# A change to a kernel

A Trainium2 kernel in raw Bass. Each change is traced through the code before it is run; then its result is given, and at the end why.

## The inputs

From the reference program:

~~~python
D_MODEL = 1024
BATCH = 1
SEQ = 256
DEPTH = 2
HEAD_DIM = 64
BLOCK = 128
A_Q_HEADS = 8
A_KV_HEADS = 2
A_WINDOW = 128
B_Q_HEADS = 8
B_KV_HEADS = 2
CMP_LEN = 32
CMP_STRIDE = 16
CMP_HIDDEN = 128
SLC_LEN = 64
N_SLC = 16
N_LOCAL_SLC = 2
B_WINDOW = 512
D_FF = 2816
CONV_WIDTH = 3
ROPE_THETA = 10000.0
EPS = 1e-6
TINY = 1e-30
A_WIDTH = A_Q_HEADS * HEAD_DIM
A_KV_WIDTH = A_KV_HEADS * HEAD_DIM
B_WIDTH = B_Q_HEADS * HEAD_DIM
B_KV_WIDTH = B_KV_HEADS * HEAD_DIM
N_NSA_GATES = 3 * B_Q_HEADS
IN_SIZES = (A_WIDTH, A_KV_WIDTH, A_KV_WIDTH,
            B_WIDTH, B_KV_WIDTH, B_KV_WIDTH, B_KV_WIDTH, B_KV_WIDTH, B_KV_WIDTH, B_KV_WIDTH,
            N_NSA_GATES, D_MODEL, D_MODEL)
IN_COLS = sum(IN_SIZES)
MIX_WIDTH = D_MODEL
ATTN_HEADS = 8
ATTN_HEAD_DIM = 64
ATTN_DIM = ATTN_HEADS * ATTN_HEAD_DIM
CONV_DIM = D_MODEL // 4
POOL_WINDOWS = (2, 4, 8, 16)
N_POOL_GROUPS = len(POOL_WINDOWS)
POOL_DIM = D_MODEL // 4
POOL_GD = POOL_DIM // N_POOL_GROUPS
Q_BLOCK = 128
def setup_inputs(seed=0):
    out = dict(first_inputs(seed))
    for name, value in second_inputs(seed + 1).items():
        if name != "x":
            out[name + "_2"] = value
    return out
def setup_inputs(seed=0):
    import zlib
    import numpy as np
    out = dict(_drawn_inputs(seed))
    spreads = {}
    factors = {'cmp_b1': 4.194, 'ffn_conv_b': 3.927, 'pool_scale_2': 4.378}
    for name, (base, spread) in spreads.items():
        noise = np.random.default_rng([zlib.crc32(name.encode()), seed]).standard_normal(out[name].shape)
        drawn = base * np.exp(spread * noise) if base else spread * noise
        out[name] = __import__('jax').numpy.asarray(drawn.astype(out[name].dtype))
    for name, factor in factors.items():
        out[name] = (out[name] * factor).astype(out[name].dtype)
    return out
~~~

## The kernel

This version passes the check below. Parts that the changes do not touch are left out, as marked.

~~~python
from contextlib import ExitStack
import numpy as np
import concourse.bass as bass
from concourse import mybir
F32 = mybir.dt.float32
F32R = mybir.dt.float32r
I32 = mybir.dt.int32
ALU = mybir.AluOpType
ACT = mybir.ActivationFunctionType
AX_X = mybir.AxisListType.X
ds = bass.ds
P = 128
S = 256
D = 1024
KD = D // P
DEPTH = 2
FF = 2816
KF = FF // P
HD = 64
# ... lines 20 to 22 left out
SCALE = HD ** -0.5
# ... lines 24 to 28 left out
HALF = 512
TWO_PI = 2.0 * np.pi
PI_A = 6.28125
PI_B = float(np.float32(np.round((TWO_PI - PI_A) * 2.0 ** 20) / 2.0 ** 20))
# ... lines 33 to 38 stand in the diff
for _k, _w in CONST.items():
    CONST_AT[_k] = (_n, _w)
    _n += _w
CONST_COLS = _n
def host_constants():
    c = np.zeros((P, CONST_COLS), np.float32)
    def put(name, a):
        at, w = CONST_AT[name]
        c[:, at:at + w] = np.asarray(a, np.float32).reshape(P, w)
    i = np.arange(P)
    put("ident", np.eye(P))
# ... lines 50 to 69 left out
RINGP = 5
class Plan:
# ... lines 72 to 82 left out
    def token_major(self, groups, skew):
        n, c0, base = len(groups), self.chunks, self.passes
        def done(i, th):
            return base + i + 1 + (skew if th and i >= n - skew else 0)
        for i, (_, ks) in enumerate(groups):
            self.size.append(len(ks) * HALF)
            self.free.append(("pass", done(i, 1)))
        self.chunks += n
        self.passes += n + skew
        return dict(c=c0, groups=groups, skew=skew, late=n - skew < n // 2, half=(done(n // 2 - 1, 0), done(n // 2 - 1, 1)),
                    last=(done(n - 1, 0), done(n - 1, 1)))
# ... lines 94 to 97 left out
        return self.token_major([(dh, list(range(x, y))) for dh in range(2) for x, y in zip(cuts, cuts[1:])], 3)
    def out(self):
        return self.token_major([(dh, list(range(x, x + 4))) for dh in range(2) for x in (0, 4)], 3)
    def first_block(self):
# ... lines 102 to 108 left out
        p["mix_tile"] = [t for kind, _, _, t in p["branch"] if kind == "mix"]
# ... lines 110 to 112 left out
    def second_block(self):
        p = {"up": [self.up()], "down": [self.down()]}
        p["in"] = [self.wide(2) for _ in range(10)]
        p["out"] = self.out()
        p["up"].append(self.up())
# ... lines 118 to 123 stand in the diff
VALS = [5, 13, 15]
KEYS = [(4, KA), (12, KS), (14, KW)]
UNITS = [(g, qb, hs) for g in range(2) for qb, hs in
         ((0, [4 * g + r for r in range(4)]), (1, [4 * g, 4 * g + 1]), (1, [4 * g + 2, 4 * g + 3]))]
MAPS = [(u, 0) for u in range(6)] + [(u, b) for u in range(6) for b in (1, 2)]
LAST_MAP = list(range(6)) + [7 + 2 * u for u in range(6)]
def build(nc, a, out):
    ctx = ExitStack()
    top = [(nc.sbuf_base + 31) // 32 * 32]
    def sb(name, shape, dt=F32, at=None):
        size = (int(np.prod(shape[1:])) * 4 + 31) // 32 * 32
        if at is None:
            at = top[0]
            top[0] += size
        return nc.alloc_sbuf_tensor_at(name, list(shape), dt, offset=at), at, at + size
# ... lines 139 to 141 left out
    hsA = sb("hsA", [P, KD, 2 * S], F32R)[0]
    hsB, hsB_at, hsB_end = sb("hsB", [P, KD, 2 * S], F32R)
# ... lines 144 to 147 left out
    low, low_at, _ = sb("low", [P, 4, S])
    ns = sb("ns", [P, 2, 8])[0]
    cq, cq_at, _ = sb("cq", [P, 2, S])
# ... lines 151 to 154 left out
    nones = sb("nones", [P, P])[0]
    col = sb("col", [P, 2])[0]
    vecT = sb("vecT", [P, 20])[0]
# ... lines 158 to 170 left out
    VC = sb("VC", [16, 2, HD], at=cq_at)[0]
    H = sb("H", [P, 2, D], at=hsB_at)[0]
    GS = sb("GS", [48, 2 * S], at=hsB_at)[0]
    RH = sb("RH", [P, 2, 16, 60], F32R, at=hsB_at + 8192)[0]
    wg = sb("wg", [P, DEPTH, KD, 24], at=hsB_at + 8192)[0]
    HC = sb("HC", [P, 2, 30], at=hsB_at + 8192 + 7680)[0]
# ... lines 177 to 183 stand in the diff
        assert w[0] <= ws_end, (name, w[0], ws_end)
        return h
    U1 = ws("U1", [P, 16, S])
    QR = ws("QR", [P, 4, S])
    KSW = ws("KSW", [P, 3, S])
    rows_at = w[0]
    PB = ws("PB", [P, RINGP, 512])
    PC = sb("PC", [P, 2, 8, 16], at=w[0])[0]
    PT = ws("PT", [P, 2, 512])
    SGE = ws("SGE", [P, 6, S])
    w[0] = ws_at
    SG = ws("SG", [P, 4, S])
    TA = ws("TA", [P, 4, S])
    MX = ws("MX", [P, 2, S])
    MS = ws("MS", [P, KD, 2 * S], F32R)
# ... lines 199 to 207 stand in the diff
    ones = sb("ones", [1, P], at=ws_at + 4 * D)[0]
    w[0] = rows_at
    rows = ws("rows", [P, 6, P])
    posi = ws("posi", [P, S], I32)
    ang = ws("ang", [P, 6, S])
    assert top[0] <= nc.sbuf_usable_end, (top[0], nc.sbuf_usable_end)
    PCT = U1[0:16, 8:16, :].rearrange("p (n j) t -> p n (j t)", n=4)
    bank = [ctx.enter_context(nc.psum_tensor(f"bank{n}", [P, 512], F32)) for n in range(8)]
    def C(name):
        at, n = CONST_AT[name]
        return const[:, at:at + n]
    ident = C("ident")
    B1, PSC, CV2 = 0, 4, 8
    def sem(name):
        return ctx.enter_context(nc.semaphore(name))
    landed = [sem(f"landed{n}") for n in range(RAW)]
    whi_ready, wlo_ready = sem("whi_ready"), sem("wlo_ready")
    rows_in, params_in, wg_in, consts_in, ident_in, masks_in = sem("rows_in"), sem("params_in"), sem("wg_in"), sem("consts_in"), sem("ident_in"), sem("masks_in")
    x_in, g1_in, g2_in = [sem("x_in0"), sem("x_in1")], sem("g1_in"), sem("g2_in")
    cleared, angles_ready, tables_ready, params_ready = sem("cleared"), sem("angles_ready"), sem("tables_ready"), sem("params_ready")
    rows_t, rows_out, out_done = sem("rows_t"), sem("rows_out"), sem("out_done")
    act_seq, dve_seq, pool_seq = sem("act_seq"), sem("dve_seq"), sem("pool_seq")
    sum_ready, low_ready, tile_out, pass_done = sem("sum_ready"), sem("low_ready"), sem("tile_out"), sem("pass_done")
    ss_ready, bias_ready, r_ready = sem("ss_ready"), sem("bias_ready"), sem("r_ready")
    yg_ready, x_ready, h_ready, ht_ready = sem("yg_ready"), sem("x_ready"), sem("h_ready"), sem("ht_ready")
    hi_ready, hs_ready = sem("hi_ready"), sem("hs_ready")
    wg_hi, wg_split, gates_part, gates_copied = sem("wg_hi"), sem("wg_split"), sem("gates_part"), sem("gates_copied")
    cur_ready, gain_ready = sem("cur_ready"), sem("gain_ready")
    gates_sum, gates_ready = sem("gates_sum"), sem("gates_ready")
    swap_ready, swap_used = sem("swap_ready"), sem("swap_used")
    cosmul_ready, rope_done, kswap_done = sem("cosmul_ready"), sem("rope_done"), sem("kswap_done")
    vt_ready, vt_out = sem("vt_ready"), sem("vt_out")
    cmp_in, cmp_hi, cmp_rhs, cmp_hid = sem("cmp_in"), sem("cmp_hi"), sem("cmp_rhs"), sem("cmp_hid")
    cmp_kv, cmp_kv_out = sem("cmp_kv"), sem("cmp_kv_out")
    cmp_z, cmp_x, cmp_e, cmp_p = sem("cmp_z"), sem("cmp_x"), sem("cmp_e"), sem("cmp_p")
    cmp_t, cmp_t_out = sem("cmp_t"), sem("cmp_t_out")
    scores_ready, nmax_ready, exp_ready, inv_ready = sem("scores_ready"), sem("nmax_ready"), sem("exp_ready"), sem("inv_ready")
    probs_ready, pt_ready, pt_out, pv_done = sem("probs_ready"), sem("pt_ready"), sem("pt_out"), sem("pv_done")
# ... lines 246 to 252 stand in the diff
    sc_ready, pool_in, pool_sum = sem("sc_ready"), sem("pool_in"), sem("pool_sum")
    block = ctx.enter_context(nc.Block())
    def parts(c):
# ... lines 256 to 299 left out
        return bank[EXTRA[t] if t in EXTRA else PLACED.get(t, t % 4)]
# ... lines 301 to 311 left out
    def z_bank(h):
        return bank[(4, 5, 2, 3)[h % 4]]
    class Seq:
        def __init__(self, eng, s):
            self.eng, self.s, self.n = eng, s, 0
        def link(self, ins):
            self.n += 1
            ins.then_inc(self.s, 1)
            self.eng.wait_ge(self.s, self.n)
    @block.sync
    def _(sp):
# ... lines 323 to 341 left out
        def panel(c, w_, c0):
            v = w_[:, c0:c0 + 256].rearrange("(k p) n -> p k n", p=P)
            d = raw[:, c % RAW, :].rearrange("p (k n) -> p k n", n=256)
            load(c, [(d[:, x:x + 4], v[:, x:x + 4]) for x in (0, 4)])
# ... lines 346 to 350 left out
        def token_major(stage, w_):
            for i, (dh, ks) in enumerate(stage["groups"]):
                c, n = stage["c"] + i, len(ks)
                v = w_[ks[0] * P:(ks[0] + n) * P, half(dh)].rearrange("(k p) n -> p k n", p=P)
                d = raw[:, c % RAW, 0:n * HALF].rearrange("p (k n) -> p k n", n=HALF)
                load(c, [(d[:, x:y], v[:, x:y]) for x, y in ((0, n // 2), (n // 2, n))])
        at = CONST_AT["mask_cmp"][0]
# ... lines 358 to 360 left out
        for L, p in enumerate(PLAN.one):
# ... lines 362 to 387 left out
            for j, (c, _) in enumerate(p["up"]):
# ... lines 389 to 391 left out
            token_major(p["down"], a["ffn_w_down"][L])
        for L, p in enumerate(PLAN.two):
            n = 2 * DEPTH + 3 * L
            def ffn(f, n_):
                for j, (c, _) in enumerate(p["up"][f]):
                    two(c, [a[nm][L, f, :, j * P:j * P + P] for nm in ("ffn_w_gate_2", "ffn_w_up_2")])
                    if j == 6:
                        gains(n_)
# ... lines 400 to 406 stand in the diff
            ffn(1, n + 3)
        for th in range(2):
            sp.wait_ge(x_ready, x_at(LAST, th, 1))
# ... lines 410 to 412 left out
    def _(act):
        seq = Seq(act, act_seq)
        cut, squares = [0], [0]
        def f(out_, in_, func, **kw):
            if func == ACT.Copy:
                return nc.scalar.activation(out_, in_, func, **kw)
            kw.setdefault("bias", 0.0)
            kw.setdefault("scale", 1.0)
            return nc.scalar.activation(out_, in_, func, **kw)
        def split_to(c, part=1):
            while cut[0] < min(2 * c + part + 1, 2 * PLAN.chunks):
# ... lines 424 to 429 left out
                f(whi[c_ % RING][:, x:y], raw[:, c_ % RAW, x:y], ACT.Copy).then_inc(whi_ready, 1)
        def low_copy(t, n=S, scale=1.0):
            act.wait_ge(sum_ready, t + 1)
            if t in EXTRA:
                act.wait_ge(tile_out, t - 3)
            f(low[:, t % 4, 0:n], tile_bank(t)[:, n:2 * n], ACT.Copy, scale=scale).then_inc(low_ready, 1)
# ... lines 436 to 446 left out
        def rsqrt(n, th, which, factor):
# ... lines 448 to 451 left out
            f(ns[:, th, k + 3:k + 4], ns[:, th, k + 3:k + 4], ACT.Exp, scale=-0.5).then_inc(r_ready, 1)
# ... lines 453 to 471 left out
        def high(n, th):
            for dh in range(2):
                act.wait_ge(ht_ready, h_at(n, th, dh))
                hT = y_bank(th, dh)[:, :].rearrange("p (k t) -> p k t", t=P)
                f(hsA[:, 4 * dh:4 * dh + 4, th * P:th * P + P], hT, ACT.Copy).then_inc(hi_ready, 1)
        def token_major(n, tiles):
            stage = STAGES[n - 1]
            steps = len(stage["groups"])
            for i in range(steps - stage["skew"] + 1):
                split_to(stage["c"] + i + 3)
                if i == min(steps // 2, steps - stage["skew"]):
                    act.preload_act_table_set("natural_log_exp_and_others")
                    act.wait_ge(tile_out, tiles)
                    first_square(n, 0)
                    if not stage["late"]:
                        first_square(n, 1)
            return stage["c"] + steps - stage["skew"] + 4
# ... lines 489 to 505 left out
        for L, p in enumerate(PLAN.one):
            n0, t0 = 2 * L, p["in"][0][1]
            in_cs = [c for c, _ in p["in"]] + [p[k][n][0] for n in range(2) for k in ("early", "cmp")]
            for c in range(12):
# ... lines 510 to 548 left out
                if c in (9, 11):
                    n = c // 2 - 4
                    act.wait_ge(tile_out, p["cmp"][n][1] + 1)
                    f(HC[:, n, :], HC[:, n, :], ACT.Gelu_apprx_tanh,
                      bias=vecT[:, B1 + 2 * L + n:B1 + 2 * L + n + 1]).then_inc(cmp_hid, 1)
# ... lines 554 to 563 left out
            done = len(MAPS) * L
            for i in range(len(MAPS) + SKEW + 3):
# ... lines 566 to 583 left out
                if 0 <= m < len(MAPS):
                    act.wait_ge(pt_ready, done + m + 1)
                    if m >= 2:
                        act.wait_ge(pv_done, done + m - 1)
                    f(PT[:, m % 2, :], bank[6 + m % 2][:, :], ACT.Copy).then_inc(pt_out, 1)
                if i < len(MAPS):
# ... lines 590 to 592 left out
                    s_ = st[:, i % RINGP]
                    act.wait_ge(nmax_ready, done + i + 1)
# ... lines 595 to 602 left out
            def sigmoids(j):
                g_ = gate_place(j)
                for n in range(2):
                    f(g_[:, n, :], g_[:, n, :], ACT.Sigmoid).then_inc(sg_ready, 1)
            for j in range(EARLY):
                if 0 < j < 3:
                    low_copy(p["fill"] + 1 + j)
                if j == 0:
                    act.wait_ge(tile_out, fourth + 2)
                sigmoids(j)
            def mixed_hi(x):
                for m in range(2):
                    j = 2 * x + m
                    act.wait_ge(mix_ready, 8 * L + j + 1)
                    f(MS[:, j, 0:S], MX[:, m, :], ACT.Copy).then_inc(mix_hi, 1)
            for n_, (kind, x, c, t) in enumerate(p["branch"]):
# ... lines 619 to 624 left out
                if kind == "gate":
                    act.wait_ge(tile_out, t + 2)
# ... lines 627 to 633 left out
            for j, (c, t) in enumerate(p["up"]):
# ... lines 635 to 642 left out
                for n in range(2):
                    act.wait_ge(tile_out, t + n + 1)
# ... lines 645 to 647 left out
                    f(CB[:, s, n, :], UB[:, s, n, 2:S + 2], ACT.Identity,
                      scale=convT[:, 2, k:k + 1], bias=convT[:, 3, k:k + 1]).then_inc(c0_ready, 1)
# ... lines 650 to 653 left out
        for L, p in enumerate(PLAN.two):
            n0 = 2 * DEPTH + 3 * L
            def ffn(k, n_):
                hid0 = KF * (DEPTH + 2 * L + k)
                act.preload_act_table_set("silu_and_others")
                for j, (c, t) in enumerate(p["up"][k]):
# ... lines 660 to 662 left out
                    act.wait_ge(tile_out, t + 1)
                    if j >= 2:
                        act.wait_ge(hid_ready, hid0 + j - 1)
                    f(CB[:, j % 2, 0, :], UB[:, j % 2, 0, 2:S + 2], ACT.Silu).then_inc(act_ready, 1)
                    split_to(c + 3, 1)
# ... lines 668 to 673 stand in the diff
                    low_copy(t + k, scale=SCALE if n < 2 else 1.0)
                for q in range(4):
                    if (8 + q) // 2 + 1 == n:
                        act.wait_ge(vt_ready, 3 * DEPTH + 4 * L + q + 1)
# ... lines 678 to 710 stand in the diff
    @block.vector
    def _(dve):
        seq = Seq(dve, dve_seq)
        v = nc.vector
        cut = [0]
        def split_to(c, part=1):
            while cut[0] < min(2 * c + part + 1, 2 * PLAN.chunks):
# ... lines 718 to 721 left out
                v.tensor_tensor(wlo[c_ % RING][:, x:y], raw[:, c_ % RAW, x:y], whi[c_ % RING][:, x:y].bitcast(F32), ALU.subtract)\
                    .then_inc(wlo_ready, 1)
        def tile_sum(t, dst, n=S, scale=1.0):
            b = t % 4
            dve.wait_ge(low_ready, t + 1)
            if scale == 1.0:
                v.tensor_tensor(dst, tile_bank(t)[:, 0:n], low[:, b, 0:n], ALU.add).then_inc(tile_out, 1)
            else:
                v.scalar_tensor_tensor(dst, tile_bank(t)[:, 0:n], scale, low[:, b, 0:n], ALU.mult, ALU.add).then_inc(tile_out, 1)
        def bias(n, th, which, factor):
            dve.wait_ge(ss_ready, ss_at(n, th, 2 * which))
            k = 4 * which
            v.tensor_scalar(ns[:, th, k + 2:k + 3], ns[:, th, k:k + 1], factor / D, factor * EPS, ALU.mult, ALU.add).then_inc(bias_ready, 1)
        def gained(n, th, dh):
            v.tensor_tensor(H[:, th, half(dh)], y_bank(th, dh)[:, :], G1[:, half(dh)], ALU.mult).then_inc(yg_ready, 1)
# ... lines 737 to 743 left out
        def norm(n, next_c):
            for th in range(2):
# ... lines 746 to 749 left out
                for dh in range(2):
                    v.scalar_tensor_tensor(X[:, th, half(dh)], H[:, th, half(dh)], ns[:, th, 3:4], X[:, th, half(dh)],
                                           ALU.mult, ALU.add).then_inc(x_ready, 1)
# ... lines 753 to 764 left out
        def scaled(n, th):
# ... lines 766 to 770 left out
            for dh in range(2):
                v.scalar_tensor_tensor(H[:, th, half(dh)], X[:, th, half(dh)], ns[:, th, 7:8],
                                       G2[:, half(dh)] if n else bank[6 + dh][:, :], ALU.mult, ALU.mult).then_inc(h_ready, 1)
# ... lines 774 to 780 left out
        def token_major(n):
            stage = STAGES[n - 1]
            steps = len(stage["groups"])
            for i in range(steps - stage["skew"] + 1):
                split_to(stage["c"] + i + 3)
                if i == min(steps // 2, steps - stage["skew"]):
                    first_gains(n, (0,) if stage["late"] else (0, 1))
            return stage["c"] + steps - stage["skew"] + 4
# ... lines 789 to 833 left out
        for L, p in enumerate(PLAN.one):
            n0, t0 = 2 * L, p["in"][0][1]
# ... lines 836 to 844 left out
            def cmp_build(n):
# ... lines 846 to 848 left out
                for g in range(2):
                    src = U1[HD * g:HD * g + HD, KCB + n, :].rearrange("p (c l) -> p l c", l=16)
                    for par in range(2):
                        for h in range(2):
                            ins = v.tensor_tensor(
# ... lines 854 to 898 left out
            for qb in range(2):
                for par in range(2):
                    ins = v.tensor_tensor(PC[:, qb, par:8:2, 0:N_CMP], z[par][:, qb, :, 0:N_CMP],
# ... lines 902 to 917 left out
            done = len(MAPS) * L
            for i in range(len(MAPS) + SKEW + 3):
# ... lines 920 to 923 left out
                if i < len(MAPS):
# ... lines 925 to 928 left out
                    s_ = st[:, i % RINGP]
# ... lines 930 to 937 left out
                    if br == 0:
                        seq.link(ins)
                        ins = v.tensor_tensor(s_[:, 2, 0:nh], s_[:, 0, 0:nh], sink[:, L, hd], ALU.add)
                    ins.then_inc(nmax_ready, 1)
                m = i - 1
                if 0 <= m < len(MAPS):
# ... lines 944 to 946 left out
                    s_ = st[:, m % RINGP]
# ... lines 948 to 952 left out
                    v.reciprocal(s_[:, 3, 0:nh], s_[:, 1, 0:nh]).then_inc(inv_ready, 1)
# ... lines 954 to 956 left out
                if m in LAST_MAP:
# ... lines 958 to 960 left out
                    v.tensor_tensor(dst(1), src, dst(0).bitcast(F32), ALU.subtract).then_inc(o_done, 1)
            def mixed_lo(x):
                for m in range(2):
                    j = 2 * x + m
                    dve.wait_ge(mix_hi, 8 * L + j + 1)
                    v.tensor_tensor(MS[:, j, S:2 * S], MX[:, m, :], MS[:, j, 0:S].bitcast(F32), ALU.subtract).then_inc(mix_split, 1)
# ... lines 967 to 991 left out
            dve.wait_ge(ht_ready, h_at(n0 + 1, 1, 1))
            seq.link(v.memset(UB[:, :, :, 0:2], 0.0))
            def conv(j):
                y = CB[:, j % 2]
                for k in (1, 0):
                    for n in range(2):
# ... lines 998 to 1002 left out
                        ins = v.scalar_tensor_tensor(y[:, n, :], UB[:, j % 2, n, k:S + k], convT[:, k, at:at + 1], y[:, n, :],
# ... lines 1004 to 1020 left out
        for L, p in enumerate(PLAN.two):
            n0 = 2 * DEPTH + 3 * L
            def ffn(k, n_):
                hid0 = KF * (DEPTH + 2 * L + k)
                for j, (c, t) in enumerate(p["up"][k]):
                    if j >= 2:
                        dve.wait_ge(hid_ready, hid0 + j - 1)
                    for n in range(2):
                        tile_sum(t + n, UB[:, j % 2, n, 2:S + 2])
                    split_to(c + 3)
                nxt = token_major(n_)
                norm(n_, nxt)
            ffn(0, n0 + 1)
# ... lines 1034 to 1060 stand in the diff
    @block.gpsimd
    def _(pool):
        seq = Seq(pool, pool_seq)
        g_ = nc.gpsimd
        def product(hid0, j, other, t=None):
# ... lines 1066 to 1068 left out
            if t is not None:
                pool.wait_ge(tile_out, t + 2)
# ... lines 1071 to 1074 left out
            g_.tensor_tensor(dst[:, S:2 * S], HB[:, j % 2, :], dst[:, 0:S].bitcast(F32), ALU.subtract).then_inc(hid_ready, 1)
        def pin(dst, src, s_):
            pool.dma_start(dst, src).then_inc(s_, 16)
# ... lines 1078 to 1098 left out
        for L, p in enumerate(PLAN.one):
            t0 = p["in"][0][1]
            for r, t in enumerate(ROPE):
                pool.wait_ge(tile_out, t0 + t + 1)
                if r >= 2:
                    pool.wait_ge(rope_done, 11 * L + r - 1)
                g_.tensor_tensor(cq[:, r % 2, :], U1[:, PLACE[t], :], cosT[:, :], ALU.mult).then_inc(cosmul_ready, 1)
# ... lines 1106 to 1118 left out
            for j in range(KD):
# ... lines 1120 to 1122 left out
                pool.wait_ge(tile_out, p["mix_tile"][q] + mix_order(q).index((m, 1)) + 1)
                g_.tensor_tensor(TA[:, 2 * m, :], TA[:, 2 * m, :], sg[:, 0, :], ALU.mult)
                seq.link(g_.tensor_tensor(TA[:, 2 * m + 1, :], TA[:, 2 * m + 1, :], sg[:, 1, :], ALU.mult))
                if j >= 2:
                    pool.wait_ge(mix_split, 8 * L + j - 1)
                g_.tensor_tensor(MX[:, m, :], TA[:, 2 * m, :], TA[:, 2 * m + 1, :], ALU.add).then_inc(mix_ready, 1)
# ... lines 1129 to 1131 left out
        for L, p in enumerate(PLAN.two):
            def ffn(k):
                for j, (_, t) in enumerate(p["up"][k]):
                    product(KF * (DEPTH + 2 * L + k), j, UB[:, j % 2, 1, 2:S + 2], t)
# ... lines 1136 to 1157 stand in the diff
                for k in range(2 + 2 * n):
                    w_ = 1 << k
                    seq.link(g_.tensor_tensor(PS[:, k + 1, 16:], PS[:, k, 16:], PS[:, k, 16 - w_:16 + S - w_], ALU.add))
                d = PS[:, 0, 16:]
                cnt = C("count").rearrange("p (n c) -> p n c", n=2)
                for hf in range(2):
                    rr = slice(HD * hf, HD * hf + HD)
                    sm = PS[rr, 1 + 2 * n + hf, 16:]
                    seq.link(g_.tensor_scalar(d[rr, :], sm, C("width")[rr, n:n + 1], 1.0, ALU.mult, ALU.mult))
# ... lines 1167 to 1172 stand in the diff
        mm = nc.tensor.matmul
        g32 = dict(skip_group_check=True)
        def chunk_here(c):
            pe.wait_ge(wlo_ready, 2 * c + 2)
        def tile(t, c, ks, beside=None, n=S):
            out_, slot = tile_bank(t), c % RING
            assert t not in EXTRA
            if t >= 4:
                pe.wait_ge(tile_out, t - 3)
            for x, (at, rhs) in enumerate(ks):
                def high():
                    return mm(out_[:, 0:2 * n], whi[slot][:, at:at + P], rhs[:, 0:2 * n], start=x == 0, stop=False, **g32)
# ... lines 1185 to 1212 left out
        def enter(n, chunks, at):
            def both(k, th):
                return hsA[:, k, :].rearrange("p (x t) -> p x t", x=2)[:, :, th * P:th * P + P]
            for c, t in chunks:
                pe.wait_ge(whi_ready, 2 * c + 2)
                for dh in range(2):
                    pe.wait_ge(hs_ready, h_at(n, 0, dh))
                    for m in range(2):
                        if dh == 0 and t + m >= 4 and t + m not in EXTRA:
                            pe.wait_ge(tile_out, t + m - 3)
# ... lines 1223 to 1251 left out
        def token_major(n, src, waits=None, insert=None):
            stage = STAGES[n - 1]
            groups, skew, c0 = stage["groups"], stage["skew"], stage["c"]
            steps, k_end = len(groups), groups[-1][1][-1]
            def products(i, th, ks=None):
                dh, mine = groups[i]
                s = (c0 + i) % RING
                y = y_bank(th, dh)[:, :]
                for x, k in enumerate(mine):
                    if ks is not None and k not in ks:
                        continue
                    if waits is not None and th == 0 and dh == 0:
                        pe.wait_ge(*waits(k))
                    hi, lo = src[:, k, th * P:th * P + P], src[:, k, S + th * P:S + th * P + P]
                    mm(y, hi, whi[s][:, x * HALF:x * HALF + HALF], start=k == 0, stop=False, **g32)
                    mm(y, lo, whi[s][:, x * HALF:x * HALF + HALF], start=False, stop=False, **g32)
                    ins = mm(y, hi, wlo[s][:, x * HALF:x * HALF + HALF], start=False, stop=k == k_end, **g32)
                return ins
            for i in range(steps - skew):
                chunk_here(c0 + i)
                for th in range(2):
                    ins = products(i, th)
                ins.then_inc(pass_done, 1)
            for i in range(steps - skew, steps):
                chunk_here(c0 + i)
                products(i, 0).then_inc(pass_done, 1)
            for i in range(steps - skew, steps):
                if i < steps - 1 or n == LAST:
                    products(i, 1).then_inc(pass_done, 1)
                else:
                    ks = groups[i][1]
                    ins = products(i, 1, ks[:insert])
                    if insert < len(ks):
                        transposes(n, 0)
                        ins = products(i, 1, ks[insert:])
                    ins.then_inc(pass_done, 1)
# ... lines 1288 to 1294 left out
        for L, p in enumerate(PLAN.one):
            n0, t0 = 2 * L, p["in"][0][1]
# ... lines 1297 to 1317 left out
            for c in range(9):
# ... lines 1319 to 1331 left out
                if c == 5:
                    pe.wait_ge(gates_copied, L + 1)
                    for b in range(2):
                        g_ = bank[4][:, 24 * b:24 * b + 24]
# ... lines 1336 to 1390 left out
            done = len(MAPS) * L
# ... lines 1392 to 1394 left out
            for i in range(len(MAPS) + SKEW + 1):
                if i < len(MAPS):
# ... lines 1397 to 1403 left out
                    for x, h in enumerate(hs):
                        r = HD * (h % 2)
                        q_ = (QR if br else U1)[r:r + HD, h // 2, qb * P:qb * P + P]
                        k_ = (U1[r:r + HD, (KA, KS, KW)[br], 0:keys] if h % 2 == g else KSW[r:r + HD, br, 0:keys])
# ... lines 1408 to 1421 left out
                if 0 <= m < len(MAPS):
                    nh = len(UNITS[MAPS[m][0]][2])
                    nk = 4 // nh
                    pe.wait_ge(probs_ready, done + m + 1)
                    if m < 2:
                        pe.wait_ge(cmp_t_out, 4 * L + m + 3)
                    else:
                        pe.wait_ge(pt_out, done + m - 1)
# ... lines 1430 to 1435 left out
                if 0 <= m < len(MAPS):
# ... lines 1437 to 1441 left out
                    pe.wait_ge(pt_out, done + m + 1)
                    if m < 2:
                        pe.wait_ge(tile_out, fourth + 2)
# ... lines 1445 to 1460 left out
                if m >= 0:
                    if m == 0:
                        pe.wait_ge(nmax_ready, done + len(MAPS))
# ... lines 1464 to 1478 left out
        for L, p in enumerate(PLAN.two):
            n0 = 2 * DEPTH + 3 * L
# ... lines 1481 to 1486 left out
            for n, ct in enumerate(p["in"]):
                if n == 0:
                    enter(n0 + 1, p["in"][:3], in_panel)
                elif n > 2:
                    two_tiles(ct, in_panel)
                for q in range(4):
                    if (8 + q) // 2 + 1 == n:
                        pe.wait_ge(tile_out, p["in"][0][1] + 8 + q + 1)
                        if q >= 2:
                            pe.wait_ge(vt_out, 3 * DEPTH + 4 * L + q - 1)
                        for b in range(2):
                            ins = nc.tensor.transpose(bank[6 + q % 2][:, b * P:b * P + P], U2[:, 8 + q, b * P:b * P + P], ident)
# ... lines 1499 to 1539 stand in the diff
N_PARAMS = 1 + 2 * 5
INPUTS = ["x", "positions", "attn_pre_gain", "attn_post_gain", "ffn_pre_gain", "ffn_post_gain", "w_in", "attn_sinks",
          "cmp_pos_emb", "cmp_w1", "cmp_b1", "cmp_w2", "w_branch_a", "w_branch_b", "w_out", "ffn_w_up", "ffn_conv_w",
          "ffn_conv_b", "ffn_w_down", "norm_g_2", "ffn_w_gate_2", "ffn_w_up_2", "ffn_w_down_2", "w_in_2", "conv_w_2",
# ... lines 1544 to 1556 left out
~~~

## The check

Each version is built for the chip and then run in the instruction-level simulator with its race detector on. The run must end, and the outputs must be finite and agree with the reference within bounds. A version can fail by a data race, a semaphore race, a deadlock, NaN or inf, wrong values, a read of memory that it has not written, or a refusal by the build. The simulator fills memory that was never written with NaN and refuses most reads of bytes that still belong to an earlier tile.

## Change 1, to the kernel above

~~~diff
--- before.py
+++ after.py
@@ -33,6 +33,7 @@
 PI_C = float(np.float32(TWO_PI - PI_A - PI_B))
 ROUND = 12582912.0
 PI_MAX = 3.1415925
+Z_MAX = 20.0
 CONST = {"ident": 128, "swap": 128, "ntri": 128, "stick": 128, "mask_a": 256, "mask_c": 256, "pair": 24,
          "mask_cmp": 32, "count": 32, "width": 2, "freq": 1, "sign": 1}
 CONST_AT, _n = {}, 0
@@ -118,6 +119,7 @@
         p["down"].append(self.down())
         return p
 PLAN = Plan()
+PANELS = [0, 1, 2, 3, 4, 5, 9, 8, 7, 6]
 QA, KA, KS, KW, VW, QB, KCB, VCB, VA, VS = 0, 4, 5, 6, 7, 8, 12, 13, 14, 15
 PLACE = [QA, QA + 1, QA + 2, QA + 3, KA, VA, QB, QB + 1, QB + 2, QB + 3, KCB, VCB, KS, VS, KW, VW]
 ROPE = [0, 1, 2, 3, 4, 6, 7, 8, 9, 12, 14]
@@ -177,7 +179,9 @@
     UB, _, ub_end = sb("UB", [P, 2, 2, S + 2], at=hsB_at)
     CB, _, cb_end = sb("CB", [P, 2, 2, S], at=ub_end)
     HB, _, hb_end = sb("HB", [P, 2, S], at=cb_end)
-    assert hb_end <= hsB_end
+    identR, _, id_end = sb("identR", [P, P], F32R, at=hb_end)
+    stickR, _, stick_end = sb("stickR", [P, 2, P], F32R, at=id_end)
+    assert stick_end <= hsB_end
     w = [ws_at]
     def ws(name, shape, dt=F32):
         h, _, w[0] = sb(name, shape, dt, at=w[0])
@@ -199,9 +203,8 @@
     w[0] = ws_at
     U2 = ws("U2", [P, 20, S])
     V2 = ws("V2", [P, 2, 512])
-    SPA = ws("SPA", [P, 2, 384])
-    SPB = ws("SPB", [P, 2, 384])
-    AB = ws("AB", [P, 2, 384])
+    SP = ws("SP", [P, 4, 384])
+    AB = ws("AB", [P, 4, 384])
     CU = ws("CU", [P, 2, S + 2])
     PS = ws("PS", [P, 5, S + 16])
     gain0 = sb("gain0", [1, D], at=ws_at)[0]
@@ -246,7 +249,8 @@
     o_hi, o_done = sem("o_hi"), sem("o_done")
     sg_ready, mix_ready, mix_hi, mix_split = sem("sg_ready"), sem("mix_ready"), sem("mix_hi"), sem("mix_split")
     c0_ready, conv_ready, act_ready, hid_ready = sem("c0_ready"), sem("conv_ready"), sem("act_ready"), sem("hid_ready")
-    z_ready, ln_ready, sp_ready = sem("z_ready"), sem("ln_ready"), sem("sp_ready")
+    z_ready, min_ready, ln_ready, sp_ready = sem("z_ready"), sem("min_ready"), sem("ln_ready"), sem("sp_ready")
+    stick_in = sem("stick_in")
     cum_ready, ab_ready = sem("cum_ready"), sem("ab_ready")
     stick_pv, stick_hi, stick_done = sem("stick_pv"), sem("stick_hi"), sem("stick_done")
     side_hi, side_done = sem("side_hi"), sem("side_done")
@@ -400,7 +404,7 @@
                 token_major(p["down"][f], a["ffn_w_down_2"][L, f])
             ffn(0, n + 1)
             for s, (c, _) in enumerate(p["in"]):
-                panel(c, a["w_in_2"][L], s * 256)
+                panel(c, a["w_in_2"][L], PANELS[s] * 256)
                 if s == 6:
                     gains(n + 2)
             token_major(p["out"], a["w_out_2"][L])
@@ -668,6 +672,11 @@
                 nxt = token_major(n_, p["up"][k][-1][1] + 2)
                 norm(n_, nxt)
             ffn(0, n0 + 1)
+            if L == 0:
+                f(identR[:, :], ident, ACT.Copy)
+                for x in range(2):
+                    ins = f(stickR[:, x, :], C("stick"), ACT.Copy)
+                ins.then_inc(stick_in, 1)
             for n, (c, t) in enumerate(p["in"]):
                 split_to(c + 3)
                 for k in range(2):
@@ -678,33 +687,40 @@
                         f(V2[:, :, q * P:(q + 1) * P], bank[6 + q % 2][:, 0:S].rearrange("p (b k) -> p b k", k=P), ACT.Copy)\
                             .then_inc(vt_out, 1)
             act.preload_act_table_set("natural_log_exp_and_others")
-            for i in range(8 + 3):
-                if i < 8:
-                    act.wait_ge(z_ready, 8 * L + i + 1)
-                    if i >= 2:
-                        act.wait_ge(sp_ready, 8 * L + i - 1)
-                    s_ = SPA[:, i % 2, :]
-                    seq.link(f(s_, z_bank(i)[:, 0:384], ACT.Abs))
-                    seq.link(f(s_, s_, ACT.Exp, scale=-1.0))
-                    f(s_, s_, ACT.Ln, bias=col[:, 1:2]).then_inc(ln_ready, 1)
-                h = i - 1
-                if 0 <= h < 8:
-                    act.wait_ge(cum_ready, 8 * L + h + 1)
-                    if h >= 2:
-                        act.wait_ge(stick_pv, 8 * L + h - 1)
-                    f(AB[:, h % 2, :], z_bank(h)[:, 0:384], ACT.Exp).then_inc(ab_ready, 1)
-                h = i - 3
-                if 0 <= h < 8:
-                    act.wait_ge(stick_pv, 8 * L + h + 1)
-                    r = HD * (h % 2)
-                    f(hsA[r:r + HD, h // 2, 0:S], bank[6 + h % 2][0:HD, 0:S], ACT.Copy).then_inc(stick_hi, 1)
-            for n in range(2):
-                act.wait_ge(sc_ready, 2 * L + n + 1)
-                f(hsA[:, 4 + n, 0:S], U2[:, 12 + n, :], ACT.Copy).then_inc(side_hi, 1)
-            for n in range(2):
+            def logs(h):
+                s_ = SP[:, h % 4, :]
+                act.wait_ge(min_ready, 8 * L + h + 1)
+                seq.link(f(s_, s_, ACT.Exp))
+                f(s_, s_, ACT.Ln, bias=col[:, 1:2]).then_inc(ln_ready, 1)
+            def sticks(h):
+                act.wait_ge(cum_ready, 8 * L + h + 1)
+                f(AB[:, h % 4, :], z_bank(h)[:, 0:384], ACT.Exp).then_inc(ab_ready, 1)
+            def heads_hi(s):
+                act.wait_ge(stick_pv, 4 * L + s + 1)
+                f(hsA[:, s, 0:S], bank[6 + s % 2][:, 0:S], ACT.Copy).then_inc(stick_hi, 1)
+            def pooled_hi(n):
                 act.wait_ge(pool_sum, 2 * L + n + 1)
                 k = PSC + 2 * L + n
                 f(hsA[:, 6 + n, 0:S], bank[n][:, 0:S], ACT.Copy, scale=vecT[:, k:k + 1]).then_inc(side_hi, 1)
+            def conv_hi(n):
+                act.wait_ge(sc_ready, 2 * L + n + 1)
+                f(hsA[:, 4 + n, 0:S], U2[:, 12 + n, :], ACT.Copy).then_inc(side_hi, 1)
+            for h in range(8):
+                logs(h)
+                if h >= 2:
+                    sticks(h - 2)
+                if h == 5:
+                    heads_hi(0)
+                if h == 7:
+                    heads_hi(1)
+            sticks(6)
+            for n in range(2):
+                pooled_hi(n)
+            sticks(7)
+            heads_hi(2)
+            for n in range(2):
+                conv_hi(n)
+            heads_hi(3)
             nxt = token_major(n0 + 2, p["up"][1][0][1])
             norm(n0 + 2, nxt)
             ffn(1, n0 + 3)
@@ -1034,27 +1050,42 @@
             for n, (c, t) in enumerate(p["in"]):
                 split_to(c + 3)
                 for k in range(2):
-                    tile_sum(t + k, U2[:, 2 * n + k, :], scale=SCALE if n < 2 else 1.0)
-            for i in range(8 + 3):
-                h = i
-                if 0 <= h < 8:
-                    dve.wait_ge(ln_ready, 8 * L + h + 1)
-                    v.scalar_tensor_tensor(SPB[:, h % 2, :], z_bank(h)[:, 0:384], 0.0, SPA[:, h % 2, :],
-                                           ALU.max, ALU.add).then_inc(sp_ready, 1)
-                h = i - 3
-                if 0 <= h < 8:
-                    dve.wait_ge(stick_hi, 8 * L + h + 1)
-                    r = HD * (h % 2)
-                    v.tensor_tensor(hsA[r:r + HD, h // 2, S:2 * S], bank[6 + h % 2][0:HD, 0:S],
-                                    hsA[r:r + HD, h // 2, 0:S].bitcast(F32), ALU.subtract).then_inc(stick_done, 1)
-            for n in range(2):
+                    tile_sum(t + k, U2[:, 2 * PANELS[n] + k, :], scale=SCALE if n < 2 else 1.0)
+            def clamped(h):
+                dve.wait_ge(z_ready, 8 * L + h + 1)
+                v.tensor_scalar(SP[:, h % 4, :], z_bank(h)[:, 0:384], Z_MAX, None, ALU.min).then_inc(min_ready, 1)
+            def softplus(h):
+                dve.wait_ge(ln_ready, 8 * L + h + 1)
+                v.tensor_tensor(SP[:, h % 4, :], z_bank(h)[:, 0:384], SP[:, h % 4, :], ALU.max).then_inc(sp_ready, 1)
+            def heads_lo(s):
+                dve.wait_ge(stick_hi, 4 * L + s + 1)
+                v.tensor_tensor(hsA[:, s, S:2 * S], bank[6 + s % 2][:, 0:S], hsA[:, s, 0:S].bitcast(F32), ALU.subtract)\
+                    .then_inc(stick_done, 1)
+            def pooled_lo(n):
                 dve.wait_ge(side_hi, 4 * L + n + 1)
-                v.tensor_tensor(hsA[:, 4 + n, S:2 * S], U2[:, 12 + n, :], hsA[:, 4 + n, 0:S].bitcast(F32), ALU.subtract).then_inc(side_done, 1)
-            for n in range(2):
-                dve.wait_ge(side_hi, 4 * L + n + 3)
                 k = PSC + 2 * L + n
                 v.scalar_tensor_tensor(hsA[:, 6 + n, S:2 * S], bank[n][:, 0:S], vecT[:, k:k + 1],
                                        hsA[:, 6 + n, 0:S].bitcast(F32), ALU.mult, ALU.subtract).then_inc(side_done, 1)
+            def conv_lo(n):
+                dve.wait_ge(side_hi, 4 * L + n + 3)
+                v.tensor_tensor(hsA[:, 4 + n, S:2 * S], U2[:, 12 + n, :], hsA[:, 4 + n, 0:S].bitcast(F32), ALU.subtract)\
+                    .then_inc(side_done, 1)
+            for h in range(3):
+                clamped(h)
+            for h in range(8):
+                softplus(h)
+                if h + 3 < 8:
+                    clamped(h + 3)
+                if h == 5:
+                    heads_lo(0)
+                if h == 7:
+                    heads_lo(1)
+            for n in range(2):
+                pooled_lo(n)
+            heads_lo(2)
+            for n in range(2):
+                conv_lo(n)
+            heads_lo(3)
             nxt = token_major(n0 + 2)
             norm(n0 + 2, nxt)
             ffn(1, n0 + 3)
@@ -1136,22 +1167,9 @@
                 pool.wait_ge(hid_ready, KF * (DEPTH + 2 * L + k + 1))
             ffn(0)
             pool.wait_ge(params_ready, 1)
-            pool.wait_ge(tile_out, p["in"][-1][1] + 2)
+            pool.wait_ge(tile_out, p["in"][6][1] + 2)
             seq.link(g_.memset(CU[:, :, 0:2], 0.0))
             seq.link(g_.memset(PS[:, :, 0:16], 0.0))
-            for n in range(2):
-                gb, y, t = U2[:, 12 + n, :], U2[:, 14 + n, :], U2[:, 16 + n, :]
-                def tap(k):
-                    at = CV2 + 6 * L + 2 * k + n
-                    return vecT[:, at:at + 1]
-                seq.link(g_.tensor_tensor(CU[:, n, 2:S + 2], y, t, ALU.mult))
-                g_.tensor_scalar(y, CU[:, n, 0:S], tap(0), 1.0, ALU.mult, ALU.mult)
-                seq.link(g_.tensor_scalar(t, CU[:, n, 1:S + 1], tap(1), 1.0, ALU.mult, ALU.mult))
-                seq.link(g_.tensor_tensor(y, y, t, ALU.add))
-                seq.link(g_.tensor_scalar(t, CU[:, n, 2:S + 2], tap(2), 1.0, ALU.mult, ALU.mult))
-                seq.link(g_.tensor_tensor(y, y, t, ALU.add))
-                g_.tensor_tensor(gb, gb, y, ALU.mult).then_inc(sc_ready, 1)
-                pool.wait_ge(sc_ready, 2 * L + n + 1)
             for n in range(2):
                 p_ = U2[:, 18 + n, :]
                 seq.link(g_.tensor_copy(PS[:, 0, 16:], p_))
@@ -1167,6 +1185,22 @@
                     seq.link(g_.tensor_tensor(d[rr, 0:16], sm[:, 0:16], cnt[rr, n, :], ALU.mult))
                 g_.tensor_tensor(p_, d, p_, ALU.subtract).then_inc(pool_in, 1)
                 pool.wait_ge(pool_in, 2 * L + n + 1)
+            pool.wait_ge(tile_out, p["in"][8][1] + 2)
+            for n in range(2):
+                y, t = U2[:, 14 + n, :], U2[:, 16 + n, :]
+                def tap(k):
+                    at = CV2 + 6 * L + 2 * k + n
+                    return vecT[:, at:at + 1]
+                seq.link(g_.tensor_tensor(CU[:, n, 2:S + 2], y, t, ALU.mult))
+                g_.tensor_scalar(y, CU[:, n, 0:S], tap(0), 1.0, ALU.mult, ALU.mult)
+                seq.link(g_.tensor_scalar(t, CU[:, n, 1:S + 1], tap(1), 1.0, ALU.mult, ALU.mult))
+                seq.link(g_.tensor_tensor(y, y, t, ALU.add))
+                seq.link(g_.tensor_scalar(t, CU[:, n, 2:S + 2], tap(2), 1.0, ALU.mult, ALU.mult))
+                seq.link(g_.tensor_tensor(y, y, t, ALU.add))
+            pool.wait_ge(tile_out, p["in"][9][1] + 2)
+            for n in range(2):
+                g_.tensor_tensor(U2[:, 12 + n, :], U2[:, 12 + n, :], U2[:, 14 + n, :], ALU.mult).then_inc(sc_ready, 1)
+            pool.wait_ge(sc_ready, 2 * L + 2)
             ffn(1)
     @block.tensor
     def _(pe):
@@ -1499,41 +1533,58 @@
                         ins.then_inc(vt_ready, 1)
             pe.wait_ge(vt_out, 3 * DEPTH + 4 * L + 4)
             pe.wait_ge(tile_out, p["in"][-1][1] + 2)
-            stick = C("stick")
             done = 8 * L
-            for i in range(8 + 2):
-                if i < 8:
-                    r = HD * (i % 2)
-                    q_, k_ = U2[r:r + HD, i // 2, :], U2[r:r + HD, 4 + i // 2, :]
-                    b_ = z_bank(i)
-                    if i >= 4:
-                        pe.wait_ge(ab_ready, done + i - 3)
+            if L == 0:
+                pe.wait_ge(stick_in, 1)
+            def logits(s):
+                pair = [(z_bank(h), U2[HD * (h % 2):HD * (h % 2) + HD, s, :], U2[HD * (h % 2):HD * (h % 2) + HD, 4 + s, :])
+                        for h in (2 * s, 2 * s + 1)]
+                if s >= 2:
+                    pe.wait_ge(ab_ready, done + 2 * s - 2)
+                for b_, q_, k_ in pair:
                     mm(b_[:, 0:S], k_[:, 0:P], q_, start=True, stop=False, **g32)
+                for b_, q_, k_ in pair:
                     mm(b_[:, S:S + P], k_[:, P:S], q_[:, P:S], start=False, stop=False, **g32)
-                    mm(b_[:, 0:P], ident, stick, start=False, stop=False, **g32)
-                    mm(b_[:, S:S + P], ident, stick, start=False, stop=False, **g32).then_inc(z_ready, 1)
-                h = i - 1
-                if 0 <= h < 8:
-                    b_, s_ = z_bank(h), SPB[:, h % 2, :]
-                    pe.wait_ge(sp_ready, done + h + 1)
-                    mm(b_[:, 0:S], C("ntri"), s_[:, 0:S], start=False, stop=False, **g32)
-                    mm(b_[:, S:S + P], C("ntri"), s_[:, S:S + P], start=False, stop=False, **g32)
-                    mm(b_[:, P:S], nones[:, :], s_[:, S:S + P], start=False, stop=True, **g32).then_inc(cum_ready, 1)
-                h = i - 2
-                if 0 <= h < 8:
-                    pe.wait_ge(ab_ready, done + h + 1)
-                    if h >= 2:
-                        pe.wait_ge(stick_done, done + h - 1)
-                    b_ = bank[6 + h % 2]
-                    mm(b_[0:HD, 0:S], V2[:, 0, h * HD:h * HD + HD], AB[:, h % 2, 0:S], start=True, stop=False, **g32)
-                    mm(b_[0:HD, P:S], V2[:, 1, h * HD:h * HD + HD], AB[:, h % 2, S:S + P], start=False, stop=True, **g32)\
-                        .then_inc(stick_pv, 1)
+                for b_, _, _ in pair:
+                    mm(b_[:, :].rearrange("p (x t) -> p x t", x=2)[:, :, 0:P], identR[:, :], stickR[:, :, :],
+                       start=False, stop=False, **g32).then_inc(z_ready, 1)
+            def sums(h):
+                b_, s_ = z_bank(h), SP[:, h % 4, :]
+                pe.wait_ge(sp_ready, done + h + 1)
+                mm(b_[:, 0:S + P], C("ntri"), s_, start=False, stop=False, **g32)
+                mm(b_[:, P:S], nones[:, :], s_[:, S:S + P], start=False, stop=True, **g32).then_inc(cum_ready, 1)
+            def values(s):
+                b_ = bank[6 + s % 2]
+                pe.wait_ge(ab_ready, done + 2 * s + 2)
+                if s >= 2:
+                    pe.wait_ge(stick_done, 4 * L + s - 1)
+                for e in range(2):
+                    h = 2 * s + e
+                    mm(b_[HD * e:HD * e + HD, 0:S], V2[:, 0, h * HD:h * HD + HD], AB[:, h % 4, 0:S], start=True, stop=False, **g32)
+                for e in range(2):
+                    h = 2 * s + e
+                    ins = mm(b_[HD * e:HD * e + HD, P:S], V2[:, 1, h * HD:h * HD + HD], AB[:, h % 4, S:S + P],
+                             start=False, stop=True, **g32)
+                ins.then_inc(stick_pv, 1)
+            logits(0)
+            logits(1)
             for n in range(2):
                 pe.wait_ge(pool_in, 2 * L + n + 1)
                 mm(bank[n][:, 0:S], poolw[:, L, n, :], U2[:, 18 + n, :], start=True, stop=True, **g32).then_inc(pool_sum, 1)
-            pe.wait_ge(stick_done, done + 8)
-            pe.wait_ge(side_done, 4 * L + 4)
-            token_major(n0 + 2, hsA, None, 2)
+            for h in range(3):
+                sums(h)
+            logits(2)
+            values(0)
+            sums(3)
+            sums(4)
+            logits(3)
+            values(1)
+            sums(5)
+            sums(6)
+            values(2)
+            sums(7)
+            values(3)
+            token_major(n0 + 2, hsA, lambda k: (stick_done, 4 * L + k + 1) if k < 4 else (side_done, (4 * L + k - 1, 4 * L + k - 5)[k > 5]), 2)
             ffn(1, n0 + 3)
     ctx.close()
 N_ROWS = 3 + 4 + 2
~~~

### Trace

1. Hunks in the diff's order.
 - `Z_MAX = 20.0` is added, and `PANELS` reorders the last four `w_in_2` panels to 9, 8, 7, 6.
 - `identR` and `stickR` (F32R) go after `HB` in the `hsB` bytes.
 - `SPA`, `SPB` and two-slot `AB` become `SP` and `AB` with four slots each. `CU` and `PS` move up.
 - Semaphores `min_ready` and `stick_in` are added. `stick_pv`, `stick_hi` and `stick_done` now count pairs (4 per layer).
 - Sync loads panel `PANELS[s]`.
 - Scalar fills `identR` and `stickR` and runs a new schedule of `logs`, `sticks`, `heads_hi`, `pooled_hi`, `conv_hi`.
 - Vector gains `clamped` and a new order with `softplus`, `heads_lo`, `pooled_lo`, `conv_lo`.
 - GpSimd does pooling first, then the convolution taps, then the gates.
 - Tensor is unrolled into `logits`, `sums` and `values`.

2. Space in `hsB`: `UB` is 2·2·258·4 = 4128 bytes, `CB` 4096, `HB` 2048, `identR` 512, `stickR` 1024, so `stick_end` is at 11808. `hsB` is 8·512·4 = 16384, so the new assertion holds. `RH` covers 8192 to 15872 of the same bytes, but its `cmp` users belong to the first block, and the copies run after `ffn(0)` of the second.

3. Space in the `ws` region: `U2` 20480, `V2` 4096, `SP` 6144, `AB` 6144, `CU` 2064 (padded to 2080), `PS` 5440. The end is at 44384, against 41312 before. The printed first-block layout ends at 16384+4096+3072+10240+4096+6144 = 44032, so the new end is 352 bytes beyond it. The value of `ws_end` is in a left-out line. The question stays open, with nothing printed that shows an overflow.

4. Panel order: position 6 holds panel 9 (`U2[18..19]`), position 7 panel 8 (16, 17), position 8 panel 7 (14, 15), position 9 panel 6 (12, 13). GpSimd waits for `p["in"][6][1] + 2` before reading 18 and 19, `p["in"][8][1] + 2` before 14 and 16, and `p["in"][9][1] + 2` before 12. The `V2` transposes use tiles 8 to 11, positions 4 and 5, which do not move. Each read follows its `tile_sum`.

5. New operands: `identR` and `stickR` are both F32R, written by an activation Copy. The output view `"p (x t) -> p x t"` with x=2 cut to `0:P` names columns 0–127 and 256–383, the places that the two old matmuls had. Does `start=True` on the second half in `values` hurt the first? The Trainium skill's PSUM page says the clearing covers only the written quadrants, and e=0 and e=1 write partitions 0–63 and 64–127. That closes it.

6. Softplus arithmetic: max(z, ln(1+exp(min(z,20)))) gives z above 20, the logarithm below, and 0 for a strongly negative masked z. The value is sound.

7. Slot reuse of `AB`: `sticks(4)` overwrites slot 0. It comes after `heads_hi(0)` in Scalar's program, which waits `stick_pv >= 4L+1`, so `values(0)` has read the slot. `sticks(6)` and `sticks(7)` come after `heads_hi(1)`. Slots of `SP`: `clamped(4)` waits `z_ready` 8L+5, raised in `logits(2)`, which itself waits `ab_ready >= done + 2`, after `sums(0)`. Reuse is ordered.

8. That last wait calls for a check of progress, since Vector now waits on Tensor for heads ahead of the one that it finishes. Take L=0, done=0.
 - Tensor's order: `logits(0)` (heads 0, 1; `z_ready` reaches 2), `logits(1)` (heads 2, 3; reaches 4), the two pool matmuls, then `for h in range(3): sums(h)`, then `logits(2)` (heads 4, 5; reaches 6).
 - Vector's order: `clamped(0)`, `clamped(1)`, `clamped(2)`; then at h=0 `softplus(0)`, `clamped(3)`; at h=1 `softplus(1)`, `clamped(4)`; at h=2 `softplus(2)`, `clamped(5)`.

9. First trips. `clamped(0..2)` need `z_ready` 1, 2, 3 and are met by `logits(0)` and `logits(1)`. Scalar runs `logs(0)`, `logs(1)`, `logs(2)`. `softplus(0)` waits `ln_ready` 1 and raises `sp_ready` to 1. `clamped(3)` needs `z_ready` 4, which is met. `softplus(1)` raises `sp_ready` to 2. The pool matmuls need `pool_in`, which GpSimd raises from panel 9 alone, so Tensor passes them and runs `sums(0)` (needs 1) and `sums(1)` (needs 2).

10. Now Vector is at `clamped(4)`: `dve.wait_ge(z_ready, 8 * L + h + 1)`, needing 5. `z_ready` stands at 4. Tensor is at `sums(2)`: `pe.wait_ge(sp_ready, done + h + 1)`, needing 3. `sp_ready` stands at 2. The third increment of `sp_ready` is in `softplus(2)`, behind `clamped(4)` on Vector. The fifth increment of `z_ready` is in `logits(2)`, behind `sums(2)` on Tensor.

11. Can anything break the cycle? In the printed code `z_ready` is raised only by the stick matmul of `logits`, and `sp_ready` only in `softplus`. Scalar can finish `sticks(0)`, `logs(3)` and `sticks(1)`, then `logs(4)` waits for `min_ready` 5, which is `clamped(4)` itself. Scalar therefore stops as well. The waits are instructions of each engine's own program, so nothing after them is issued. With `range(2)` heads of lookahead the order would differ, but the text has `h + 3` on one side and `range(3)` on the other. The cycle does not depend on timing.

12. Remaining places: `conv_lo` waits `side_hi` 4L+3 and 4L+4, matching pool first and convolution second. The lambda for `token_major` maps k=4, 5 to `side_done` 4L+3, 4L+4 and k=6, 7 to 4L+1, 4L+2, which is consistent with that order. `heads_hi(1)` on bank 7 and `values(3)` waiting `stick_done` 4L+2 agree.

13. Weighing: the cycle between `clamped(4)` and `sums(2)` is met on every schedule, in the first layer of the second block. The unseen `ws_end` could only bring a build assertion forward, and no printed line supports that. No race was found ahead of the stop. The forecast is that the run will hang with Vector, Tensor and Scalar waiting on one another.

Verdict before the run: it deadlocks (chance of passing: 3 in 100).

### Result

The version deadlocked.

~~~text
DeadlockException: Deadlock detected!
simulate(): machine quiescent with 64 timeline(s) still parked — deadlock:
  core 0 I-16406: parked on SemWait { wait: SyncWait { sync_type: semaphore, id: 186, ant_name: Some("sp_ready"), wait_mode: sem_ge_imm, wait_value: Some(3), wait_reg: None }, receive_overhead_ns: 29 }
  core 0 I-3405: parked on SemWait { wait: SyncWait { sync_type: semaphore, id: 184, ant_name: Some("min_ready"), wait_mode: sem_ge_imm, wait_value: Some(5), wait_reg: None }, receive_overhead_ns: 8 }
[cut]
~~~

## Trying a fix

Step 10 found it: I-16406, `sp_ready` 3, is `sums(2)`; I-3405, `min_ready` 5, is `logs(4)`, as step 11 says. The same slip recurs: `clamped(6)` precedes `softplus(4)`, but `sums(4)` precedes `logits(3)`. A lookahead of two on Vector cures both.

~~~diff
--- before.py
+++ after.py
@@ -1071,10 +1071,10 @@
                 v.tensor_tensor(hsA[:, 4 + n, S:2 * S], U2[:, 12 + n, :], hsA[:, 4 + n, 0:S].bitcast(F32), ALU.subtract)\
                     .then_inc(side_done, 1)
-            for h in range(3):
+            for h in range(2):
                 clamped(h)
             for h in range(8):
                 softplus(h)
-                if h + 3 < 8:
-                    clamped(h + 3)
+                if h + 2 < 8:
+                    clamped(h + 2)
                 if h == 5:
                     heads_lo(0)
~~~

`softplus(2)` now precedes `clamped(4)` and `softplus(4)` precedes `clamped(6)`, so `sums(2)` and `sums(4)` can pass and both later `logits` follow. Counts and space stay the same, and slot reuse still hangs on `z_ready`. Scalar's `logs(2)` and `logs(3)` need only `softplus(0)` and `softplus(1)` first. The risk left is a later fault that the hang hid, such as the banks of `token_major`, whose lines are left out. Chance of passing: 86 in 100.

The patched version passed the check.

The pass confirms that a lookahead of two lets both later `logits` through, and it showed no later fault; the patched version was not run on a chip. The patch cures the fault. It gives up one head of lookahead: `clamped(2)` now follows `softplus(0)`. Tensor could be mended instead, with `logits(2)` before `sums(2)` and `logits(3)` between `sums(3)` and `sums(4)`. That order was not run, and the pair at `clamped(6)` was not tested alone.

## Why change 1 failed

The deciding rule comes from the code: each program issues its waits in order, so two engines stop for good when each needed increment lies behind the other's wait. Before the change Vector's softplus loop had no wait on `z_ready`, and Tensor issued the logits of head `i` before the sums of head `i - 1`.

A chip would hang too. The Trainium skill's page on debugging hangs names an unsatisfiable set of semaphore waits as a usual cause; not run.

The trace in hindsight. The forecast before the run was right. Steps 10 and 11 decided it and hold, and step 11 also pointed at a lookahead of `range(2)`, which the patched version uses. The trace stopped at the first cycle; the pair of `clamped(6)` and `sums(4)` would have closed a second one behind it. Recounted, the region ends of 44384, 41312 and 44032 bytes and `stick_end` at 11808 agree with the shapes.

Step 3 left `ws_end` open because its value is in a left-out line; that the kernel was built and simulated settles that the new layout fits. Scalar and Vector stop before any `heads_hi`, `heads_lo`, `conv_hi` or `conv_lo`, so the slot and `side_done` checks of steps 7 and 12 rest on the code and on the pass of the patched version.

To carry over. When a change lets one engine work several heads ahead, list the programs of all the engines in the chain, here Vector, Tensor and Scalar, side by side with the semaphore counts. Check that no look-ahead wait, here `clamped(4)`, stands before the increment that the producer needs to reach the matching step, here `logits(2)`. Then repeat the check for every later group, here `clamped(6)` and `logits(3)`.
